# A change to a kernel

A Trainium2 kernel in Tile. Each change is traced through the code before it is run; then its result is given, and at the end why.

## The inputs

From the reference program:

~~~python
D_MODEL = 2048
BATCH = 1
SEQ = 256
DEPTH = 2
N_A_LAYERS = DEPTH // 2
N_B_LAYERS = DEPTH - N_A_LAYERS
N_META = 16
D_FF = 4 * D_MODEL
GDN_HEAD_DIM = 128
GDN_QK_HEADS = D_MODEL // 128
GDN_V_HEADS = 2 * GDN_QK_HEADS
GDN_QK_DIM = GDN_QK_HEADS * GDN_HEAD_DIM
GDN_V_DIM = GDN_V_HEADS * GDN_HEAD_DIM
GDN_CONV_DIM = 2 * GDN_QK_DIM + GDN_V_DIM
GDN_IN_DIM = GDN_CONV_DIM + GDN_V_DIM + 2 * GDN_V_HEADS
GDN_CONV_K = 4
CHUNK = 64
DIFF_HEADS = D_MODEL // 256
DIFF_QK_DIM = 128
DIFF_V_DIM = 2 * DIFF_QK_DIM
DIFF_Q_DIM = DIFF_HEADS * 2 * DIFF_QK_DIM
DIFF_KV_DIM = DIFF_Q_DIM + DIFF_HEADS * DIFF_V_DIM
ROT_DIM = DIFF_QK_DIM // 4
ROPE_THETA = 500000.0
Q_BLOCK = 128
EPS = 1e-6
kernel_name = 'yoco_gdn_diffattn_hybrid'
_drawn_inputs = setup_inputs
def setup_inputs(seed: int = 0) -> dict:
    key = jax.random.key(seed)
    ks = jax.random.split(key, 17)
    f32 = jnp.float32
    def dense(k, shape, fan_in):
        return jax.random.normal(k, shape, f32) * fan_in ** -0.5
    def gain(k, shape):
        return 1.0 + 0.05 * jax.random.normal(k, shape, f32)
    x = jax.random.normal(ks[0], (BATCH, SEQ, D_MODEL), f32)
    meta_tokens = jax.random.normal(ks[1], (N_META, D_MODEL), f32)
    norm_gains = gain(ks[2], (DEPTH, 4, D_MODEL))
    mlp_w_up = dense(ks[3], (DEPTH, D_MODEL, D_FF), D_MODEL)
    mlp_w_down = dense(ks[4], (DEPTH, D_FF, D_MODEL), D_FF)
    gdn_w_in = dense(ks[5], (N_A_LAYERS, D_MODEL, GDN_IN_DIM), D_MODEL)
    gdn_conv_w = dense(ks[6], (N_A_LAYERS, GDN_CONV_K, GDN_CONV_DIM), GDN_CONV_K)
    gdn_a_log = jnp.log(jax.random.uniform(ks[7], (N_A_LAYERS, GDN_V_HEADS), f32, 1.0, 16.0))
    dt = jnp.exp(jax.random.uniform(ks[8], (N_A_LAYERS, GDN_V_HEADS), f32,
                                    math.log(1e-3), math.log(1e-1)))
    gdn_dt_bias = dt + jnp.log(-jnp.expm1(-dt))
    gdn_o_norm = gain(ks[9], (N_A_LAYERS, GDN_HEAD_DIM))
    gdn_w_out = dense(ks[10], (N_A_LAYERS, GDN_V_DIM, D_MODEL), GDN_V_DIM)
    kv_norm = gain(ks[11], (D_MODEL,))
    w_kv = dense(ks[12], (D_MODEL, DIFF_KV_DIM), D_MODEL)
    diff_w_q = dense(ks[13], (N_B_LAYERS, D_MODEL, DIFF_Q_DIM), D_MODEL)
    diff_lambda = 0.1 * jax.random.normal(ks[14], (N_B_LAYERS, 4, DIFF_QK_DIM), f32)
    diff_subln = gain(ks[15], (N_B_LAYERS, DIFF_V_DIM))
    diff_w_o = dense(ks[16], (N_B_LAYERS, DIFF_HEADS * DIFF_V_DIM, D_MODEL), DIFF_HEADS * DIFF_V_DIM)
    return {'x': x, 'meta_tokens': meta_tokens, 'norm_gains': norm_gains,
            'mlp_w_up': mlp_w_up, 'mlp_w_down': mlp_w_down,
            'gdn_w_in': gdn_w_in, 'gdn_conv_w': gdn_conv_w, 'gdn_a_log': gdn_a_log,
            'gdn_dt_bias': gdn_dt_bias, 'gdn_o_norm': gdn_o_norm, 'gdn_w_out': gdn_w_out,
            'kv_norm': kv_norm, 'w_kv': w_kv, 'diff_w_q': diff_w_q, 'diff_lambda': diff_lambda,
            'diff_subln': diff_subln, 'diff_w_o': diff_w_o}
def setup_inputs(seed=0):
    import zlib
    import numpy as np
    out = dict(_drawn_inputs(seed))
    spreads = {}
    factors = {'diff_lambda': 14.21}
    for name, (base, spread) in spreads.items():
        noise = np.random.default_rng([zlib.crc32(name.encode()), seed]).standard_normal(out[name].shape)
        drawn = base * np.exp(spread * noise) if base else spread * noise
        out[name] = __import__('jax').numpy.asarray(drawn.astype(out[name].dtype))
    for name, factor in factors.items():
        out[name] = (out[name] * factor).astype(out[name].dtype)
    return out
~~~

## The kernel

This version passes the check below. Parts that the changes do not touch are left out, as marked.

~~~python
import heapq
import math
from contextlib import ExitStack
import concourse.bass as bass
import concourse.tile as tile
from concourse import mybir
from concourse._compat import with_exitstack
from concourse.masks import make_identity
F32 = mybir.dt.float32
F32R = mybir.dt.float32r
I32 = mybir.dt.int32
AF = mybir.ActivationFunctionType
ALU = mybir.AluOpType
AX = mybir.AxisListType
P = 128
D = 2048
KT = D // P
HD = D // 2
NM = 16
SEQ = 256
L = SEQ + NM
EPS = 1e-6
CH = [(0, 128), (128, 128), (256, 16)]
NB = 8
PSM, PSC, PSK = 4, 2, 2
HB = 4
LAG = 2
G1 = 9
GB = 4
TQ = HB * NM
HOLD = 1
QGAP = 3.0
EARLY = 3
NSQ = 2
OUTS = (2, 4, 6, 8, 10, 12, 14, 16)
WARM_OUT = {2: 1, 6: 3, 10: 3}
ONDVE_OUT = (0, 4, 8, 12, 15)
ONPE_OUT = (2, 6, 10, 14)
RING = 1
PRE = 12, KT - 2, KT - 2, KT - 1
GATES = 12.0, 8.0
SLACKST = 7.0
LEAD, CALM = 3, 5
SPLIT_AFTER = (9, 13), (15, 15)
GROUPS = (0, 2, 4, 8, 12, 16)
GROUPS_OUT = (0, 2, 4, 8, 12, 16)
EDGE, EDGE_Y, EDGE_H = 16, 384, 32
PLACE = {"x": (4, 4, 4, 0, 0), "y": (4, 0, 0, 0)}
SQ0, SQSTEP, SQEND, KVSTEP, ROWGAP = 22.5, (1.8, 1.3), (5.5, 7.0), 1.4, 4.0
ONDVE = (0, 2, 4, 6, 8, 10, 12, 14)
ASTEP = (8.0, 4.0, 7.0)
STEP7 = (2.0, 5.0, 35.0)
SLACK, UGAP, SOLVE, STEP, OTURN = 6.0, 1.2, 40.0, 3.0, 14.0
VSLACK = (6.0, 9.4, 6.6)
SQ = 2
TGAP = 2.0
WARM = (1, 5, 7)
LAMBDA_INIT = 0.8 - 0.6 * math.exp(-0.3 * 1)
NEG = -1.0e30
NOSYNC = mybir.DependencyInfo(mybir.DependencyClass.NoSync, mybir.DependencyReason.DATA)
class Flow:
    def __init__(self):
        self.now, self.n, self.heap = 0.0, 0, []
    def add(self, gen, wait=0.0):
        self.n += 1
        heapq.heappush(self.heap, (self.now + wait, self.n, gen))
        self.tick(0.0)
    def step(self):
        due, _, gen = heapq.heappop(self.heap)
        self.now = max(self.now, due)
        wait = next(gen, None)
        if wait is not None:
            self.n += 1
            heapq.heappush(self.heap, (self.now + wait, self.n, gen))
    def tick(self, dt):
        end = self.now + dt
        while self.heap and self.heap[0][0] <= end:
            self.step()
        self.now = end
    def until(self, done):
        while not done():
            self.step()
@with_exitstack
def trunk(ctx: ExitStack, tc: tile.TileContext, a):
    nc = tc.nc
    const = ctx.enter_context(tc.tile_pool(name="const", bufs=1))
    wpool = ctx.enter_context(tc.tile_pool(name="wpool", bufs=3))
    accp = ctx.enter_context(tc.tile_pool(name="accp", bufs=1))
    xpool = ctx.enter_context(tc.tile_pool(name="xpool", bufs=1))
    npool = ctx.enter_context(tc.tile_pool(name="npool", bufs=2))
    dram = ctx.enter_context(tc.tile_pool(name="dram", bufs=2, space=bass.MemoryType.DRAM))
    psm = ctx.enter_context(tc.tile_pool(name="psm", bufs=PSM, space=bass.MemoryType.PSUM))
    def rsqrt(x, tag, shape, n=P, after=None):
        y = npool.tile(shape, F32, tag=tag + "_y", name="rs_y")[:n]
        t = npool.tile(shape, F32, tag=tag + "_t", name="rs_t")[:n]
        u = npool.tile(shape, F32, tag=tag + "_u", name="rs_u")[:n]
        first = nc.vector.tensor_scalar(y.bitcast(I32), x.bitcast(I32), -0.5, 1595980000.0, ALU.mult, ALU.add)
        if after is not None:
            in_order(first, after)
        nc.vector.scalar_tensor_tensor(t, y, 0.9267013936429613, y, ALU.mult, ALU.mult)
        nc.vector.tensor_tensor(t, t, x, ALU.mult)
# ... lines 102 to 106 left out
    ring = {"held": [], "row": [], "i": 0, "pools": [wpool] * 3, "spare": [], "upper": {}}
    flow = Flow()
    halves_of, kept = {}, []
    def halves_tile(pool, tag):
        ring[tag] = ring.get(tag, -1) + 1
        o = PLACE[tag[0]][ring[tag]]
        t = pool.tile([P, 2 * KT * L + EDGE], F32R, tag=tag, name=tag)
        t = t[:, o:o + 2 * KT * L].rearrange("p (t k l) -> p t k l", t=2, k=KT)
        h, lo = t[:, 0], t[:, 1]
        halves_of[id(h)] = t
        kept.append(h)
        return h, lo
    def load_raw(src, raw=None):
        if raw is None:
            raw = wpool.tile([P, D], F32, tag="wraw", name="wraw")
        nc.sync.dma_start(raw, src)
        return raw
    def load_w(src, how=None, raw=None, slab=None):
        raw = load_raw(src, raw)
        his, los = [], []
        with tc.high_priority() if how is None else ExitStack():
            for q in range(2):
                part = raw[:, q * HD:(q + 1) * HD]
                room = ring["spare"].pop(0) if ring["spare"] else None
                if room is None:
                    pool = ring["pools"][ring["i"] % len(ring["pools"])]
                    ring["i"] += 1
                    hi = pool.tile([P, HD], F32R, tag="whi", name="whi")
                    lo = pool.tile([P, HD], F32R, tag="wlo", name="wlo")
# ... lines 136 to 139 left out
                if slab is not None:
                    in_order(upper, ring["upper"][SPLIT_AFTER[slab - LEAD][q]])
                if way == "held":
                    if ring["square"].ins.engine == upper.ins.engine:
                        in_order(upper, ring["square"])
                    ring["held"].append((lo, part, hi))
                else:
                    eng = nc.gpsimd if way == "g" else nc.vector
                    inst = eng.tensor_tensor(lo, part, hi.bitcast(F32), ALU.subtract)
                    if q == 1 and "gate" in ring:
                        in_order(inst, ring.pop("gate"))
                    if slab is not None:
                        in_order(inst, ring["lower"])
                    if way == "between":
                        in_order(inst, ring["sum"])
                        ring["between"] = inst
                his.append(hi)
                los.append(lo)
        return his, los
    def lead(src, ways, raws={}):
        return [load_w(src[i], how, raws.get(i)) for i, how in enumerate(ways)]
    def mm_ahead(slabs, xh, xl, N, name, late):
        out = [psm.tile([P, 512], F32, tag="m", name=name) for _ in slabs]
        last = warm(out[0], WARM[2], ring["psr"])
        ready, fourth, every = range(LEAD), range(LEAD, len(slabs)), range(KT)
        both = [(s, half, 0) for s in ready for half in range(2)]
        steps = (both, range(late)), (both[:-1], range(late, KT)), ([(s, 0, 0) for s in fourth], every), \
                (both[-1:], range(late, KT)), ([(s, 0, 1) for s in ready], every), \
                ([(s, half, 1 - half) for s in fourth for half in range(2)], every)
        seen = [0] * len(slabs)
        for part, ks in steps:
            for k in ks:
                q, i = divmod(k * P, HD)
                for s, half, low in part:
                    seen[s] += 1
                    one = nc.tensor.matmul(out[s][:, :N], slabs[s][half][q][:, i:i + P], (xl if low else xh)[:, k, :N],
                                           start=seen[s] == 1, stop=seen[s] == 3 * KT)
                    in_order(one, last)
                    last = one
                    flow.tick(N / 2400.0)
        ring["mm"] = last
        return out
    def mm3(ps, hi, lo, w0, xh, xl, nk, k0, N, part=slice(None), pair=True):
        both = halves_of[id(xh)] if pair and 2 * N <= 512 else None
        for k in range(nk)[part]:
            q, i = divmod((w0 + k) * P, HD)
            wh, wl = hi[q][:, i:i + P], lo[q][:, i:i + P]
            rh, rl = xh[:, k0 + k, :N], xl[:, k0 + k, :N]
            if both is not None:
                last = k == nk - 1
                if last:
                    nc.tensor.matmul(ps[:, :N], wl, rh, start=False, stop=False)
                one = nc.tensor.matmul(ps[:, :2 * N].rearrange("p (t n) -> p t n", t=2), wh, both[:, :, k0 + k, :N],
                                       start=(k == 0), stop=last)
                if not last:
                    nc.tensor.matmul(ps[:, :N], wl, rh, start=False, stop=False)
                ring["mm"] = one
            else:
                one = nc.tensor.matmul(ps[:, :N], wh, rh, start=(k == 0), stop=False)
                nc.tensor.matmul(ps[:, :N], wl, rh, start=False, stop=False)
                ring["mm"] = nc.tensor.matmul(ps[:, :N], wh, rl, start=False, stop=(k == nk - 1))
            flow.tick(3 * N / 2400.0)
    def whole(out, ps, N, pair=True, copy=None):
        if pair and 2 * N <= 512:
            (copy or nc.vector.tensor_copy)(out, ps[:, :N])
            return nc.vector.tensor_tensor(out, out, ps[:, N:2 * N], ALU.add)
        return nc.scalar.copy(out, ps[:, :N])
    def in_order(inst, last):
        tc.add_manual_dep(inst.ins, last.ins.name, NOSYNC, reason="order")
    def warm(bank, n, after):
        for _ in range(n):
            inst = nc.tensor.matmul(bank[:, 512 - P:], ident, ident, start=True, stop=True)
            in_order(inst, after)
            after = inst
        return after
    def row_tiles(name):
        return ring["rows"].tile([P, 4, L], F32, tag="rows", name=name, bufs=KT // 4)
    def row_tile(name):
        if not ring["row"]:
            t = row_tiles(name)
            ring["row"] = [t[:, i] for i in range(4)]
        return ring["row"].pop(0)
    def add_ss(ss, src, m, N, eng, bank=None, onact=False):
        if m == 0:
            ss.append(npool.tile([P, L], F32, tag="ss", name="ss", bufs=1))
            return [nc.scalar.activation(ss[0][:, :N], src, AF.Square)]
        if bank is None or m == KT - 1:
            sq = npool.tile([P, L], F32, tag="sq", name="sq", bufs=SQ)
# ... lines 228 to 231 left out
        else:
            one = nc.vector.tensor_tensor(sq[:, :N], src, src, ALU.mult)
            eng = nc.vector
        if m == KT - 1 and onact:
            return [one, nc.vector.scalar_tensor_tensor(ss[0][:, :N], ss[0][:, :N], EPS * D / P, sq[:, :N],
                                                        ALU.add, ALU.add)]
        if m == KT - 1:
            ss.append(sq)
            return [one]
        return [one, eng.tensor_tensor(ss[0][:, :N], ss[0][:, :N], sq[:, :N], ALU.add)]
    def squares(m, N, ss, acc, gi, after=None, bank=None):
        insts = add_ss(ss, acc[:, m, :N], m, N, nc.vector, bank)
        inst = insts[-1].ins
        ring["square"] = insts[0]
        if m < PRE[gi // 2]:
            nc.scalar.activation(acc[:, m, :N], acc[:, m, :N], AF.Copy, scale=gains[:, gi, m:m + 1])
        if after is not None and m > 0:
            tc.add_manual_dep(inst, after.ins.name, NOSYNC, reason="order")
    ALL, LATE = CH, CH[:2]
    def token_means(ss, at, pool, e=None, after=None, idle=None):
        n = len(at)
        pst = pool.tile([P, 512], F32, tag="s", name="pst")
        if len(ss) > 1:
            last = nc.tensor.matmul(pst[:, :n], ident, (eps if e is None else e)[:, :n], start=True, stop=False)
            if after is not None or "mm" in ring:
                in_order(last, ring["mm"] if after is None else after)
        else:
            last = ring["mm"]
        for i, part in enumerate(ss):
            if after is not None and i == len(ss) - 1:
                last = warm(idle, WARM[0], last)
            for c, (o, w) in reversed(list(enumerate(at))):
                one = nc.tensor.matmul(pst[:, c:c + 1], part[:, o + w - P:o + w], inv, start=len(ss) == 1,
                                       stop=len(ss) == 1 or (i == len(ss) - 1 and c == 0))
                in_order(one, last)
                last = one
        ring["pst"] = last
        return pst[:, :n]
    def token_rstd(x):
        return rsqrt(x, "rsn", [P, x.shape[1]], after=ring.pop("between", None))
    def new_rows(pool):
        return pool.tile([P, 512], F32, tag="s", name="psr")
    def to_rows(y, at, psr, after=None):
        if after is not None:
            after = warm(psr, WARM[1], after)
        for c, (o, w) in enumerate(at):
            ring["psr"] = one = nc.tensor.matmul(psr[:, o:o + w], y[:, c:c + 1].broadcast_to([P, P]), ident[:, P - w:],
                                                 start=True, stop=True)
            if after is not None:
                in_order(one, after)
        return psr
    def rows_copy(psr):
        r = ring["p"].tile([P, L], F32, tag="rstd", name="rstd", bufs=1)
        nc.scalar.copy(r, psr[:, :L])
        return r
    def split_scaled(hi, lo, src, g):
        nc.scalar.activation(hi, src, AF.Copy, scale=g)
        nc.vector.scalar_tensor_tensor(lo, src, g, hi.bitcast(F32), ALU.mult, ALU.subtract)
    def load_const(name, shape):
        t = const.tile(shape, F32, name=name)
        nc.sync.dma_start(t, a[name])
        return t
# ... lines 294 to 296 left out
    x0 = start.enter_context(tc.tile_pool(name="x0", bufs=1))
    v0 = start.enter_context(tc.tile_pool(name="v0", bufs=2))
    xt = x0.tile([P, KT, L], F32, name="xt")
# ... lines 300 to 302 left out
    ident = const.tile([P, P], F32, name="ident")
    make_identity(nc, ident)
    inv = const.tile([P, 1], F32, name="inv")
    nc.gpsimd.memset(inv, 1.0 / D)
    eps = const.tile([P, 5], F32, name="eps")
    nc.gpsimd.memset(eps, EPS)
    tri = const.tile([P, P], F32, name="tri")
    nc.gpsimd.memset(tri, 1.0)
    nc.gpsimd.affine_select(tri, tri, pattern=[[1, P]], base=0, channel_multiplier=-1,
                            compare_op=ALU.is_ge, fill=0.0)
    one = tri[:, P - 1:P]
    gdnc = load_const("gdnc", [P, 64, 4])
    onorm = load_const("onorm", [P, 1])
    subln = load_const("subln", [P, 2])
    abias = const.tile([P, 2, 32], F32, name="abias")
    nc.sync.dma_start(abias, a["abias"].broadcast_to([P, 2, 32]))
    xh, xl = halves_tile(xpool, "x2")
    r0 = npool.tile([P, L], F32, tag="ss", name="r0", bufs=1)
    unscaled = {}
    with tc.tile_pool(name="ps0", bufs=2, space=bass.MemoryType.PSUM) as ps0:
        ring["p"] = v0
        xg = x0.tile([P, KT, L], F32, name="xg")
        quarters = [slice(4 * i, 4 * i + 4) for i in range(4)]
        sq4 = [v0.tile([P, 4, L], F32, tag="sq4", name="sq4", bufs=4) for _ in quarters]
# ... lines 327 to 335 left out
        def plain(m, ks):
            for k in ks:
                ring["mm"] = nc.tensor.matmul(unscaled[m][:, :L], raws[m][:, k * P:(k + 1) * P], xg[:, k, :],
                                              start=(k == 0), stop=(k == KT - 1))
        for m in raws:
            unscaled[m] = psm.tile([P, 512], F32, tag="m", name="ps_in")
# ... lines 342 to 345 left out
        with tc.high_priority():
            psr = to_rows(y, ALL, new_rows(ps0))
            for i, q in enumerate(quarters):
                inst = nc.vector.tensor_tensor(xt[:, q, :], xg[:, q, :], psr[:, None, :L].broadcast_to([P, 4, L]), ALU.mult)
                if i == 2:
                    in_order(inst, ring["gate"])
                nc.scalar.copy(xh[:, q, :], xt[:, q, :])
                inst = nc.vector.tensor_tensor(xl[:, q, :], xt[:, q, :], xh[:, q, :].bitcast(F32), ALU.subtract)
                ring.setdefault("gate", inst)
            nc.scalar.copy(r0, psr[:, :L])
        plain(0, range(6, KT))
    start.close()
    nlam = const.tile([P, 1], F32, name="nlam")
    with tc.tile_pool(name="lam", bufs=1) as lp:
        lamb = lp.tile([P, 4, P], F32, name="lamb")
        nc.sync.dma_start(lamb, a["lamb"].broadcast_to([P, 4, P]))
        lt = lp.tile([P, 2, P], F32, name="lt")
        nc.vector.tensor_tensor(lt, lamb[:, 0:4:2, :], lamb[:, 1:4:2, :], ALU.mult)
        ls = lp.tile([P, 2], F32, name="ls")
# ... lines 365 to 369 left out
    new_acc = lambda: accp.tile([P, KT, L], F32, tag="acc", name="acc")
    new_room = lambda: accp.tile([P, KT * L], F32R, tag="acc", name="room")
    with ExitStack() as gctx:
        acc = gdn(gctx, tc, a, locals())
    qpool = ctx.enter_context(tc.tile_pool(name="qpool", bufs=1))
    vpool = ctx.enter_context(tc.tile_pool(name="vpool", bufs=2))
    vpool.tile([P, EDGE_H], F32, tag="edge_v", name="edge_v", bufs=1)
    ypool = ctx.enter_context(tc.tile_pool(name="ypool", bufs=1))
    gap = ctx.enter_context(tc.tile_pool(name="gap", bufs=1))
    gap.tile([P, EDGE_Y], F32, name="edge_y")
    hpool = ctx.enter_context(tc.tile_pool(name="hpool", bufs=1))
    hT = hpool.tile([P, KT, L], F32, name="hT")
    hpool.tile([P, EDGE_H], F32, name="edge_h")
    ring["p"], ring["rows"] = vpool, qpool
    pss = ctx.enter_context(tc.tile_pool(name="pss", bufs=8 - PSM, space=bass.MemoryType.PSUM))
    def new_y():
        return halves_tile(ypool, "y2")
    def wide(stack):
        pool = stack.enter_context(tc.tile_pool(name="wx", bufs=3))
        ring["pools"] = [pool, wpool]
        ring["i"] = 0
    def narrow(stack):
        ring["pools"] = [wpool] * 3
        stack.close()
    with tc.high_priority():
        for kq in range(4):
            nc.sync.dma_start(hT[:, 4 * kq:4 * kq + 4, :], a["xT"][:, 4 * kq:4 * kq + 4, :])
    def add_normed(ss, N, gi, nxt, e=None, out=None):
        with tc.high_priority():
            at = ALL if N == L else LATE
            r1 = new_rows(pss)
            y = token_rstd(token_means(ss, at, pss, e, ring["mm"], r1))
            to_rows(y, at, r1, ring["pst"])
        groups, sums = GROUPS if out is None else GROUPS_OUT, {}
        if out is not None:
            bank = new_rows(pss)
            res = xpool.tile([P, 2 * KT * L + EDGE], F32, tag="x2", name="res")
            res = res[:, :KT * N].rearrange("p (k n) -> p k n", k=KT)
            for m in ONPE_OUT:
                sums[m] = psm.tile([P, 512], F32, tag="m", name="ps_sum")[:, :N]
                in_order(nc.tensor.matmul(sums[m], ident, hT[:, m, L - N:], start=True, stop=False), ring["psr"])
        t0 = L - N
        ts = {}
        order = {}
        pre = PRE[gi // 2]
        ring["row"] = []
        def put(key, inst):
            inst = inst.ins
            if key in order:
                tc.add_manual_dep(inst, order[key].name, NOSYNC, reason="order")
            order[key] = inst
        def gained(m):
            put("a", nc.scalar.activation(acc[:, m, :N], acc[:, m, :N], AF.Copy, scale=gains[:, gi, m:m + 1]))
        def scaled(m):
            if m not in groups:
                return
            n = groups[groups.index(m) + 1] - m
            if m % 4 == 0:
                ts["tile"] = row_tiles("t_res")
            for i in range(m, m + n):
                ts[i] = ts["tile"][:, i % 4]
            put("v", nc.vector.tensor_tensor(ts["tile"][:, m % 4:m % 4 + n, :N], acc[:, m:m + n, :N],
                                             r1[:, None, :N].broadcast_to([P, n, N]), ALU.mult))
        def added(m):
            key, eng = ("v", nc.vector) if m in (ONDVE if out is None else ONDVE_OUT) else ("g", nc.gpsimd)
            h = hT[:, m, t0:]
            if m in sums:
                one = nc.tensor.matmul(sums[m], ident, ts[m][:, :N], start=False, stop=True)
                if "warm" in order:
                    in_order(one, order["warm"])
                order["warm"] = warm(bank, WARM_OUT.get(m, 0), one)
                put("a", nc.scalar.copy(res[:, m, :], sums[m]))
            else:
                put(key, eng.tensor_tensor(h if out is None else res[:, m, :], h, ts[m][:, :N], ALU.add))
            if nxt is not None:
                hi, lo, g, s0 = nxt
                if m == 0:
                    put("v", nc.vector.tensor_scalar(hi[:, m, :L - s0], hT[:, m, s0:], gains[:, g, m:m + 1], None, ALU.mult))
                else:
                    inst = ring["upper"][m] = nc.scalar.activation(hi[:, m, :L - s0], hT[:, m, s0:], AF.Copy,
                                                                   scale=gains[:, g, m:m + 1])
                    put("a", inst)
            if out is not None and m + 1 in OUTS:
                m0 = ((0,) + OUTS)[OUTS.index(m + 1)]
                nc.sync.dma_start(out[:, m0:m + 1, :], res[:, m0:m + 1, :])
        def rest(m):
            if nxt is not None:
                hi, lo, g, s0 = nxt
                inst = ring["lower"] = nc.vector.scalar_tensor_tensor(
                    lo[:, m, :L - s0], hT[:, m, s0:], gains[:, g, m:m + 1], hi[:, m, :L - s0].bitcast(F32),
                    ALU.mult, ALU.subtract)
                put("v", inst)
        for m in range(pre, KT):
            gained(m)
        held = [tuple(t[:, q * HD // 2:(q + 1) * HD // 2] for t in half) for half in ring["held"] for q in range(2)]
        ring["held"] = []
        def rest_of_weights(after=None):
            lo, part, hi = held.pop(0)
            inst = nc.vector.tensor_tensor(lo, part, hi.bitcast(F32), ALU.subtract)
            if after is not None:
                in_order(inst, after)
            put("v", inst)
        if held:
            rest_of_weights(ring["root"])
        for m in range(2 * KT):
# ... lines 475 to 479 left out
            if m == KT - 1:
                while held:
                    rest_of_weights()
        ring["last"] = order
    def stream_squares(N, then, step, adder=None):
        ss = []
        last = ring["last"]
        yield SQ0
        for m in range(KT):
            for inst in add_ss(ss, hT[:, m, L - N:], m, N, adder or nc.gpsimd, onact=True):
                if inst.ins.engine == last["a"].engine:
                    in_order(inst, ring["evicted"])
                else:
                    key = "v" if inst.ins.engine == last["v"].engine else "g"
                    tc.add_manual_dep(inst.ins, last[key].name, NOSYNC, reason="order")
# ... lines 495 to 497 left out
    def new_x():
        return halves_tile(xpool, "x2")
    def rooms(hi, lo, skip):
        hi, lo = (t[:, KT // 4:].rearrange("p k l -> p (k l)") for t in (hi, lo))
        first = KT // 4 * L + skip
        return [(hi[:, o:o + HD], lo[:, o:o + HD]) for o in (first, first + HD, skip)]
    def mlp(layer, N, xh, xl, ahead):
        at = ALL if N == L else LATE
        e = npool.tile([P, len(at)], F32, tag="eps_q2", name="eps_q2")
        NP_ = 8
        def eps_q2(ss):
            q2 = token_means(ss, at, pss)
            nc.scalar.activation(e, q2, AF.Square, scale=EPS ** 0.5)
            yield
# ... lines 512 to 514 left out
        def up(p):
            for i in range(8):
# ... lines 517 to 522 left out
                else:
# ... lines 524 to 526 left out
                    ps = psm.tile([P, 512], F32, tag="m", name="ps_up")
# ... lines 528 to 541 left out
        def down(p):
            for mq in range(8):
                hi, lo = load_w(a["w_down"][layer, p, mq])
                for j in range(2):
                    m = 2 * mq + j
                    ps = pss.tile([P, 512], F32, tag="s", name="ps_dn")
# ... lines 548 to 565 left out
    wide_raw = xpool.tile([P, 2 * KT * L + EDGE], F32, tag="x2", name="wide_raw")
# ... lines 567 to 581 left out
def gdn(ctx, tc, a, e):
    nc = tc.nc
    const, npool, dram, psm = (e[k] for k in ("const", "npool", "dram", "psm"))
    psc = ctx.enter_context(tc.tile_pool(name="psc", bufs=PSC, space=bass.MemoryType.PSUM))
    psk = ctx.enter_context(tc.tile_pool(name="psk", bufs=PSK, space=bass.MemoryType.PSUM))
    ident, one, tri, gdnc, onorm, abias = (e[k] for k in ("ident", "one", "tri", "gdnc", "onorm", "abias"))
    load_w, mm3, rsqrt, xh, xl, new_acc, ssm = (e[k] for k in ("load_w", "mm3", "rsqrt", "xh", "xl", "new_acc", "ssm"))
    squares, flow, r0 = e["squares"], e["flow"], e["r0"]
    gc = ctx.enter_context(tc.tile_pool(name="gc", bufs=1))
    unscaled = e["unscaled"]
    def proj(m):
        if m in unscaled:
            return unscaled[m]
        hi, lo = load_w(a["w_in"][m])
        ps = psm.tile([P, 512], F32, tag="m", name="ps_in")
        mm3(ps, hi, lo, 0, xh, xl, KT, 0, L)
        return ps
    gt = ctx.enter_context(tc.tile_pool(name="gt", bufs=2))
    LATE = CH[:2]
    gk = ctx.enter_context(tc.tile_pool(name="gk", bufs=4))
    def work(name):
        return gt.tile([P, HB, P], F32, tag="g1", name=name, bufs=G1)
    def gate_tile(name):
        return work(name).rearrange("p h i -> p (h i)")[:, :L]
    nat = gc.tile([P, 3, 64], F32, name="ba_nat")
    nc.vector.memset(nat[:, 2, :], 0.0)
    gnat, ngG, eG, neG, eGL, eLast = (
        gc.tile([P, 2, 3, 32] if i == 0 else [P, 3, 32], F32, name=name)
# ... lines 610 to 612 left out
    def decays(ps):
# ... lines 614 to 616 left out
        pt = psk.tile([P, 512], F32, tag="k", name="ps_ba")
# ... lines 618 to 645 left out
        pg = psk.tile([P, 512], F32, tag="k", name="ps_g")
        pgv = pg[:, 0:192].rearrange("p (k c h) -> p k c h", k=2, h=32)
        pr = psk.tile([P, 512], F32, tag="k", name="ps_gr")
# ... lines 649 to 662 left out
        G, GL = gnat[:, 0], gnat[:, 1]
# ... lines 664 to 673 left out
    G3, eG3, neG3 = (gc.tile([P, NB], F32, name=name) for name in ("G3", "eG3", "neG3"))
    beta3 = gc.tile([TQ, NB], F32, name="beta3")
    b_dram = dram.tile([NM, 32], F32, name="b_dram", bufs=1)
    g_dram = dram.tile([32, L], F32, name="g_dram", bufs=1)
    flow.add(decays(proj(96)))
    gain_h = gc.tile([P, 1], F32, name="gain_h")
    nc.vector.tensor_scalar(gain_h, onorm, 0.5, None, ALU.mult)
    DT = gc.tile([P, 2, HB, P], F32, name="DT")
    nc.vector.memset(DT, 0.0)
    DT3, R3, ov3 = (gc.tile([P, P], F32, name=name) for name in ("DT3", "R3", "ov3"))
    UA3s = [gc.tile([P, 2, TQ], F32, name="UA3%d" % i) for i in range(2)]
    for t in (DT3, R3, ov3, *UA3s):
        nc.vector.memset(t, 0.0)
    KQ3 = gc.tile([P, 2, 2 * TQ + TQ - NM], F32, name="KQ3")
    nc.vector.memset(KQ3, 0.0)
    def conv_silu(ps, m, out):
        ac = gt.tile([P, L], F32, tag="g272", name="cv_a", bufs=GB)
        x = ps
        if m in unscaled:
            x = gt.tile([P, L], F32, tag="g272", name="cv_x", bufs=GB)
# ... lines 694 to 702 left out
    def forward(na, xt):
        parts, w, n = xt.shape
        tmp = gt.tile([parts, w, n], F32, tag="fw_t", name="fw_t", bufs=1)
        for i in range(1, n):
            b = na[:, None, 0:i + 1, i].broadcast_to([parts, w, i + 1])
            nc.vector.tensor_tensor(tmp[:, :, 0:i + 1], xt[:, :, 0:i + 1], b, ALU.mult)
            nc.vector.tensor_reduce(xt[:, :, i], tmp[:, :, 0:i + 1], AX.X, ALU.add)
    def heads(t, b):
        return t[:, :, HB * b:HB * b + HB].rearrange("p c (h r) -> p c h r", r=2)
    def keys(b):
        g = {"done": False, "free": False, "laid": False, "third": False, "gates": 0, "values": 0, "chunk": 0,
             "prev": gs[-1] if gs else None}
        st = gt.tile([P, 9], F32, tag="st", name="st")
        kq = g["kq"] = gk.tile([P, 2, 2, L], F32, tag="kq", name="kq", bufs=2)
        kn = g["kn"] = gk.tile([P, 2, 2, P], F32, tag="kn", name="kn", bufs=2)
        def stats(h, t):
            yield SLACKST + (1.0 if b == 0 else 0.0)
            pk = psk.tile([P, 512], F32, tag="k", name="ps_kn")
# ... lines 721 to 724 left out
            for c, (o, n) in enumerate(LATE):
                sq = gt.tile([P, P], F32, tag="dec", name="sqk", bufs=2)
# ... lines 727 to 736 left out
    def products(b, g, st):
# ... lines 738 to 740 left out
        kc = gk.tile([P, 2, HB, NM], F32, tag="kc", name="kc", bufs=1)
# ... lines 742 to 746 left out
        pk = psk.tile([P, 512], F32, tag="k", name="ps_kn")
        nc.tensor.transpose(pk[:, :P], kc, ident)
        sq = gt.tile([P, P], F32, tag="dec", name="sqk", bufs=2)
# ... lines 750 to 752 left out
        rows = gk.tile([P, 14], F32, tag="sc_rq", name="sc_rq", bufs=2)
        rq, nk = g["rq"], g["nk"] = rows[:, 0:9], rows[:, 9:14]
        negc = gk.tile([P, 9], F32, tag="sc_nc", name="sc_nc", bufs=2)
        sup = g["sup"] = gk.tile([P, 2, 2, 2], F32, tag="sc_sup", name="sc_sup", bufs=2)
        r2 = gt.tile([P, 5], F32, tag="r2", name="r2")
# ... lines 758 to 767 left out
        gb = gt.tile([P, HB, L], F32, tag="gb", name="gb", bufs=1)
# ... lines 769 to 777 left out
        scr = dram.tile([2, HB, 8, NM, NM], F32, name="scr")
        scr3 = dram.tile([HB, NM, NM], F32, name="scr3")
        UA = g["UA"] = []
        for c, (o, n) in enumerate(CH):
            while prev and prev["chunk"] < min(c, 1):
                yield 1.0
            if c == 2:
# ... lines 785 to 788 left out
                pu = psk.tile([P, 512], F32, tag="k", name="ps_u")
                nc.tensor.matmul(pu[:, :P], kc, kc, start=True, stop=True)
                dec = gt.tile([P, P], F32, tag="dec", name="dec", bufs=2)[:TQ, :TQ]
# ... lines 792 to 799 left out
            ua = gk.tile([P, HB, 2, P], F32, tag="UA", name="UA", bufs=3)
            UA.append(ua)
            for h in range(2):
                pu = psk.tile([P, 512], F32, tag="k", name="ps_u")
                pu_v = pu[:n, 0:2 * n].rearrange("p (t i) -> p t i", t=2)
                nc.tensor.matmul(pu_v, kq[:, h, 0, o:o + n], kq[:, h, :, o:o + n], start=True, stop=True)
                for r in range(2):
                    hv = 2 * h + r
                    dec = gt.tile([P, P], F32, tag="dec", name="dec", bufs=2)
# ... lines 809 to 825 left out
    def below(ua, n):
        um = ua[:, :, 0, :].rearrange("p h (b i) -> p h b i", i=n)
        nc.gpsimd.affine_select(um, um, pattern=[[0, HB], [n, P // n], [0, n]], base=-1, channel_multiplier=-1,
                                compare_op=ALU.is_ge, fill=0.0)
    def solve(scr, scr3):
        nb = 2 * HB * 8
        na = gt.tile([nb + HB, NM, NM], F32, tag="na", name="na", bufs=1)
        xt = gt.tile([nb + HB, NM, NM], F32, tag="xt", name="xt", bufs=1)
# ... lines 834 to 840 left out
        scr2 = dram.tile([nb, NM, NM], F32, name="scr2")
        scr4 = dram.tile([HB, NM, NM], F32, name="scr4")
# ... lines 843 to 851 left out
    def values(b, g):
        nv = g["nv"] = []
        def turned(hv, vt):
# ... lines 855 to 857 left out
            if not nv:
                nv.extend(gk.tile([P, HB, P], F32, tag="nv", name="nv", bufs=2) for _ in LATE)
                nv.append(gk.tile([TQ, P], F32, tag="nv3", name="nv3", bufs=2))
            pv = psk.tile([P, 512], F32, tag="k", name="ps_v")
# ... lines 862 to 870 left out
        for hv in range(HB):
# ... lines 872 to 874 left out
            vt = gt.tile([P, L], F32, tag="vt", name="vt", bufs=2)
            conv_silu(ps, m, vt)
            if hv == 0:
                g["vc"] = gt.tile([P, HB, NM], F32, tag="vc", name="vc", bufs=2)
            nc.scalar.copy(g["vc"][:, hv], vt[:, 256:L])
            flow.add(turned(hv, vt))
    def gates(b, g):
        oT = g["oT"] = gk.tile([P, HB, L], F32, tag="oT", name="oT", bufs=LAG + 1)
        for hv in range(HB):
            ps = proj(64 + HB * b + hv)
            t = gt.tile([P, L], F32, tag="g272", name="zt", bufs=GB)
            nc.scalar.activation(t, ps[:, :L], AF.Tanh, scale=0.5)
            nc.vector.scalar_tensor_tensor(oT[:, hv], t, 1.0, ps[:, :L], ALU.add, ALU.mult)
            g["gates"] += 1
    def core(b, g):
        kq, kn, UA, nv, rq, sup = (g[k] for k in ("kq", "kn", "UA", "nv", "rq", "sup"))
        def bank(name):
            t = psc.tile([P, 512], F32, tag="c", name=name)
            return t, t.rearrange("p (h i) -> p h i", h=HB)
        def turned(c, o, n, ov):
# ... lines 895 to 897 left out
            pT = psc.tile([P, 512], F32, tag="c", name="ps_ot")
# ... lines 899 to 912 left out
        ms = gt.tile([P, 9], F32, tag="o_ms", name="o_ms")
        nc.vector.memset(ms, 1.0)
        merged = {}
        def flat(t):
            return t.rearrange("p h j -> p (h j)")
        def merge(c):
# ... lines 919 to 944 left out
            NT = work("NT")
# ... lines 946 to 950 left out
        S = None
        for c, (o, n) in enumerate(CH):
            if c == 0:
                R = nv[0]
            elif c == 1:
# ... lines 956 to 961 left out
                R = work("R")
# ... lines 963 to 967 left out
            else:
# ... lines 969 to 982 left out
                w = gt.tile([P, P], F32, tag="g3", name="w3", bufs=1)
# ... lines 984 to 991 left out
            if c < 2:
# ... lines 993 to 995 left out
                def apply(x):
                    _, pa = bank("ps_a")
                    for hv in range(HB):
                        nc.tensor.matmul(pa[:, hv], NT[:, hv], x[:, hv], start=True, stop=True)
                    return pa
# ... lines 1001 to 1026 left out
                S2 = gt.tile([P, HB, P], F32, tag="S", name="S")
# ... lines 1028 to 1033 left out
                S = S2
# ... lines 1035 to 1066 left out
    def halves(g):
# ... lines 1068 to 1070 left out
        if not kept:
            kept.append(gt.tile([P, 2 * HB * L + EDGE], F32R, tag="oh", name="ohl", bufs=1))
# ... lines 1073 to 1094 left out
    def gate_out(b, g):
# ... lines 1096 to 1099 left out
        for mq in range(4):
            hi, lo = load_w(a["w_out"][b, mq])
            for j in range(4):
                m = 4 * mq + j
                if j % 2 == 0:
                    pair = [psm.tile([P, 512], F32, tag="m", name="ps_out") for _ in range(2)]
# ... lines 1106 to 1115 left out
                        added = e["ring"]["sum"] = nc.vector.tensor_tensor(acc[:, m, :], acc[:, m, :], ps[:, :L], ALU.add)
# ... lines 1117 to 1145 left out
def attention(tc, a, e):
    nc = tc.nc
    npool, psm, pss, qpool = (e[k] for k in ("npool", "psm", "pss", "qpool"))
    ident, subln, nlam, new_y, wide, narrow, wstack = (
        e[k] for k in ("ident", "subln", "nlam", "new_y", "wide", "narrow", "wstack"))
    split_scaled, gains, hT, ring, row_tile = (e[k] for k in ("split_scaled", "gains", "hT", "ring", "row_tile"))
# ... lines 1152 to 1155 left out
    NH = 8
    W1 = NM + P
    cs = qpool.tile([32, 2, L], F32, name="cs")
    nc.sync.dma_start(cs, a["rope"])
    shuf = list(range(16, 32)) + list(range(16))
    token_means, token_rstd, to_rows, new_rows, ALL = (
        e[k] for k in ("token_means", "token_rstd", "to_rows", "new_rows", "ALL"))
    def rope(t, t0):
        n = L - t0
        sw = npool.tile([P, L], F32, tag="sq", name="sw", bufs=SQ)[0:32]
        nc.vector.stream_shuffle(sw[:, :n], t[0:32, :n], shuf)
        nc.vector.tensor_tensor(sw[:, :n], sw[:, :n], cs[:, 1, t0:], ALU.mult)
        nc.vector.tensor_tensor(t[0:32, :n], t[0:32, :n], cs[:, 0, t0:], ALU.mult)
        nc.vector.tensor_tensor(t[0:32, :n], t[0:32, :n], sw[:, :n], ALU.add)
    def project(src, xh, xl, N, slab=None):
        hi, lo = load_w(src, None if slab is None else ("v", "v"), slab=slab)
        ps = psm.tile([P, 512], F32, tag="m", name="ps_at")
        mm3(ps, hi, lo, 0, xh, xl, KT, 0, N)
        return ps
    rq = npool.tile([P, 2], F32, name="rq")
    def normed(ss):
        y = token_rstd(token_means(ss, ALL + [(NM, P)], pss))
        nc.vector.tensor_scalar(rq[:, 0:1], y[:, 3:4], P ** -0.5, None, ALU.mult)
        nc.vector.tensor_scalar(rq[:, 1:2], y[:, 2:3], P ** -0.5, None, ALU.mult)
        yield ROWGAP
        r = rows_copy(to_rows(y, ALL, new_rows(pss)))
        for k in range(KT):
            t = ring["p"].tile([P, L], F32, tag="t_kv", name="t_kv")
            nc.gpsimd.tensor_tensor(t, hT[:, k, :], r, ALU.mult)
            split_scaled(xh[:, k, :], xl[:, k, :], t, gains[:, 8, k:k + 1])
            yield KVSTEP
# ... lines 1187 to 1203 left out
    at = astack.enter_context(tc.tile_pool(name="at", bufs=2))
    mask = at.tile([P, L], F32, name="mask", bufs=1)
# ... lines 1206 to 1208 left out
    subs = at.tile([P, 2], F32, name="subs", bufs=1)
    nc.vector.tensor_scalar(subs, subln, 1.0 - LAMBDA_INIT, None, ALU.mult)
    oh, ol = new_y()
    aTs = [at.tile([P, 2, 3, P], F32R, name="aT%d" % i, bufs=1) for i in range(2)]
# ... lines 1213 to 1218 left out
    def halved(t, part, rows, src):
        nc.scalar.copy(t[:rows, 0][part], src)
        nc.vector.tensor_tensor(t[:rows, 1][part], src, t[:rows, 0][part].bitcast(F32), ALU.subtract)
    used = [0] * NH
    def head(h, kT, vn):
        yield SLACK
        for qt in range(2):
            flow.add(block(h, qt, kT, vn), qt * QGAP)
    def block(h, qt, kT, vn):
        W = W1 + P * qt
        at_ = []
        for mp in range(2):
            psc = pss.tile([P, 512], F32, tag="s", name="ps_sc")
            nc.tensor.matmul(psc[:, :W], qTs[2 * h + mp][:, qt * P:(qt + 1) * P], kT[:, mp, :W], start=True, stop=True)
            sm = at.tile([P, L], F32, tag="sm", name="sm", bufs=4)
            nc.vector.tensor_tensor(sm[:, :W], psc[:, :W], mask[:, L - W:], ALU.add)
            mx = at.tile([P, 1], F32, tag="mx", name="mx")
            nc.vector.tensor_reduce(mx, sm[:, :W], AX.X, ALU.max, negate=True)
            nc.vector.tensor_tensor(mx, mx, rq[:, qt:qt + 1], ALU.mult)
            sume = at.tile([P, 1], F32, tag="sume", name="sume")
            nc.scalar.activation(sm[:, :W], sm[:, :W], AF.Exp, scale=rq[:, qt:qt + 1], bias=mx, accum_out=sume)
            rs = at.tile([P, 1], F32, tag="rs", name="rs", bufs=4)
# ... lines 1241 to 1246 left out
        pa = pss.tile([P, 512], F32, tag="s", name="ps_at_t")
# ... lines 1248 to 1257 left out
        po = pss.tile([P, 512], F32, tag="s", name="ps_o")
# ... lines 1259 to 1263 left out
        ov = at.tile([P, 256], F32, tag="ov", name="ov")
        nc.scalar.copy(ov, po[:, :256])
        junk = at.tile([P, 256], F32, tag="junk", name="junk", bufs=1)
        ms = at.tile([P, 2], F32, tag="ms", name="ms")
# ... lines 1268 to 1272 left out
        pT = pss.tile([P, 512], F32, tag="s", name="ps_ot")
# ... lines 1274 to 1283 left out
    def turned(h, vt, vn, half):
        yield SLACK
        assert h < 2 or used[h - 2] == 2
        pv = pss.tile([P, 512], F32, tag="s", name="ps_v")
        for c, (o, n) in enumerate(CH):
            nc.tensor.transpose(pv[:n, c * P:(c + 1) * P], vt[:, o:o + n], ident)
        q = slice(half * P, (half + 1) * P)
        halved(vn, (slice(None), slice(0, 2), q), P, pv[:, 0:256].rearrange("p (c d) -> p c d", d=P))
        halved(vn, (slice(None), 2, q), NM, pv[:NM, 256:384])
    for h in range(NH):
        kT = at.tile([P, 2, L], F32, tag="kT", name="kT")
# ... lines 1295 to 1300 left out
        for half in range(2):
            ps = project(a["w_kv"][16 + 2 * h + half], xh, xl, L)
            vt = at.tile([P, L], F32, tag="vt", name="vt")
# ... lines 1304 to 1326 left out
    def product(m, part=slice(None)):
        bank = (pss, "s") if m == EARLY else (psm, "m")
        hi, lo, ps = *load_w(a["w_o"][m]), bank[0].tile([P, 512], F32, tag=bank[1], name="ps_wo")
        mm3(ps, hi, lo, 0, oh, ol, KT, 0, SEQ, part, pair=m < KT - 1)
        return hi, lo, ps
    def finish(m, opened):
        ps = opened[-1]
        ring["sum"] = whole(acc[:, m, :SEQ], ps, SEQ, m < KT - 1)
        squares(m, SEQ, ssm, acc, 5)
# ... lines 1336 to 1347 left out
def _slabs(w, kparts, per):
    import numpy as np
    K, M = w.shape
    kt = K // kparts // P
    v = w.reshape(kparts, kt, P, M // (P * per), per, P)
    return np.ascontiguousarray(v.transpose(0, 3, 2, 4, 1, 5)).reshape(kparts, M // (P * per), P, per * kt * P)
def _by_partition(v):
    import numpy as np
    v = v.reshape(v.shape[:-1] + (v.shape[-1] // P, P))
    return np.ascontiguousarray(np.moveaxis(v, -1, 0))
# ... lines 1358 to 1386 left out
def build(arrays):
    import concourse.bacc as bacc
    nc = bacc.Bacc("TRN2", target_bir_lowering=False, num_devices=1)
    args = {k: nc.dram_tensor(k, v.shape, mybir.dt.from_np(v.dtype), kind="ExternalInput").ap() for k, v in arrays.items()}
    args["out"] = nc.dram_tensor("out", (P, KT, SEQ), F32, kind="ExternalOutput").ap()
    with tile.TileContext(nc) as tc:
        trunk(tc, args)
    return nc
def kernel(**inputs):
    import numpy as np
    from concourse.bass_utils import run_bass_kernel_spmd
    arrays = layout(inputs)
    nc = build(arrays)
    r = run_bass_kernel_spmd(nc, [arrays], core_ids=[0])
    out = r.results[0]["out"]
    return np.ascontiguousarray(out.transpose(2, 1, 0)).reshape(1, SEQ, D)
~~~

## The check

Each version is built for the chip and then run in the instruction-level simulator with its race detector on. The run must end, and the outputs must be finite and agree with the reference within bounds. A version can fail by a data race, a semaphore race, a deadlock, NaN or inf, wrong values, a read of memory that it has not written, or a refusal by the build. The simulator fills memory that was never written with NaN and refuses most reads of bytes that still belong to an earlier tile. Tile gives a tile its slot at its first write; tiles of one tag take their slots in the order in which the code first writes them, while other ready work may be reordered; a deadlock over slots is found when the kernel is built. The race detector takes semaphore waits and drains, with what follows from them, as order. Queue order serves between TensorE's matmuls and transposes, except in the row-tile case below; on another engine it does not order a compute instruction's write after an earlier compute instruction's read, whatever the distance. It also counts as data races, when nothing orders them, two engines on one PSUM bank and 32-partition quadrant, reads included; two matmuls from different row tiles of one tiling mode into one bank and quadrant; and two Pool instructions in which different Q7 cores both read or both write the same 16 partitions, the cores being counted from each operand's start partition. A wait on an engine's compute instruction covers its earlier compute instructions. Most reads of SBUF or PSUM bytes last written under another tensor's name are refused, padding included.

## Change 1, to the kernel above

~~~diff
--- before.py
+++ after.py
@@ -33,9 +33,8 @@
 EARLY = 3
 NSQ = 2
 OUTS = (2, 4, 6, 8, 10, 12, 14, 16)
-WARM_OUT = {2: 1, 6: 3, 10: 3}
 ONDVE_OUT = (0, 4, 8, 12, 15)
-ONPE_OUT = (2, 6, 10, 14)
+ONPE_OUT = (1, 2, 5, 6, 9, 10, 13, 14)
 RING = 1
 PRE = 12, KT - 2, KT - 2, KT - 1
 GATES = 12.0, 8.0
@@ -402,12 +401,14 @@
             to_rows(y, at, r1, ring["pst"])
         groups, sums = GROUPS if out is None else GROUPS_OUT, {}
         if out is not None:
-            bank = new_rows(pss)
             res = xpool.tile([P, 2 * KT * L + EDGE], F32, tag="x2", name="res")
             res = res[:, :KT * N].rearrange("p (k n) -> p k n", k=KT)
             for m in ONPE_OUT:
-                sums[m] = psm.tile([P, 512], F32, tag="m", name="ps_sum")[:, :N]
-                in_order(nc.tensor.matmul(sums[m], ident, hT[:, m, L - N:], start=True, stop=False), ring["psr"])
+                if m % 2:
+                    bank = psm.tile([P, 512], F32, tag="m", name="ps_sum")
+                    both = bank.rearrange("p (k n) -> p k n", k=2)
+                    in_order(nc.tensor.matmul(both, ident, hT[:, m:m + 2, L - N:], start=True, stop=False), ring["psr"])
+                sums[m] = both
         t0 = L - N
         ts = {}
         order = {}
@@ -434,11 +435,12 @@
             key, eng = ("v", nc.vector) if m in (ONDVE if out is None else ONDVE_OUT) else ("g", nc.gpsimd)
             h = hT[:, m, t0:]
             if m in sums:
-                one = nc.tensor.matmul(sums[m], ident, ts[m][:, :N], start=False, stop=True)
-                if "warm" in order:
-                    in_order(one, order["warm"])
-                order["warm"] = warm(bank, WARM_OUT.get(m, 0), one)
-                put("a", nc.scalar.copy(res[:, m, :], sums[m]))
+                if m % 2 == 0:
+                    one = nc.tensor.matmul(sums[m], ident, ts["tile"][:, m % 4 - 1:m % 4 + 1, :N], start=False, stop=True)
+                    if "warm" in order:
+                        in_order(one, order["warm"])
+                    order["warm"] = one
+                    put("a", nc.scalar.copy(res[:, m - 1:m + 1, :], sums[m]))
             else:
                 put(key, eng.tensor_tensor(h if out is None else res[:, m, :], h, ts[m][:, :N], ALU.add))
             if nxt is not None:
~~~

### Trace

1. The diff, hunk by hunk.
- Constants: `WARM_OUT` is removed. `ONPE_OUT` becomes `(1, 2, 5, 6, 9, 10, 13, 14)`. `OUTS` and `ONDVE_OUT` are unchanged.
- Set-up in `add_normed` with `out`: the `pss` tile `bank` (tag "s") is gone. For odd m, one `psm` tile (tag "m") is made and viewed as `both`, [128, 2, 256]. One matmul adds hT[:, m:m+2] into it. `sums[m]` is `both` for the odd m and for the even m after it.
- `added`: for odd m in `sums` nothing is computed. For even m, one matmul adds `ts["tile"][:, m % 4 - 1:m % 4 + 1, :N]`, and one ScalarE copy writes `res[:, m - 1:m + 1, :]`. The warm matmuls are gone.

2. Names. `WARM_OUT` had its only printed use in the replaced line. `bank` was used by the `warm` call in `added`, also replaced. `both` is bound at m=1 before `sums[2] = both`, and each later even m follows its odd partner. No printed line uses an unbound name.

3. Shapes and bank size. The output runs with N = SEQ = 256, since `args["out"]` is (P, KT, SEQ). 512 fp32 columns split by k=2 give n=256, and 2 × 256 × 4 = 2048 bytes, exactly one bank. The Trainium skill's PSUM page limits a matmul output to one bank, so 512 columns are legal. The moving operand hT[:, m:m+2, 16:] is [128, 2, 256] with partitions from dim 0. `mm3` already uses a three-dimensional output and moving operand. Legal.

4. PSUM accumulation. Does the second matmul find its bits set? The first has `start=True` over all 512 columns and the second has `start=False` over the same 512. Dropping the warm matmuls removes only writes to another bank. The pair accumulates h + t for m-1 and m, provided the operand is right.

5. PSUM slots. Openings at m = 1, 5, 9, 13 take four tiles of tag "m" and `PSM` is 4. The old code also took four, at 2, 6, 10, 14. The count is unchanged, and the `pss` demand falls by one. Each tile is released after its copy, and the copies wait only on their matmuls. No new slot cycle is seen here.

6. The `ts["tile"]` operand. For m=2, m % 4 - 1 = 1, slice 1:3, columns for m=1 and m=2. For m=6 the slice is again 1:3 of the second tile, and for m=14 it is 1:3 of the fourth. `GROUPS_OUT` is (0, 2, 4, 8, 12, 16), so `scaled(0)` fills slots 0-1 and `scaled(2)` slots 2-3 of the same tile. The question is whether `ts["tile"]` has already been rebound by `scaled(4)` when `added(2)` runs. The old `ts[m]` was immune to this. The body of `for m in range(2 * KT)` (lines 475 to 479) is left out, so the lag between `scaled` and `added` is unseen. This stays open and is not relied on.

7. The ScalarE copy. It reads [128, 2, 256] of PSUM and writes `res[:, m-1:m+1, :]`, same shape, fp32. At m=2 it writes columns 1 and 2, at m=14 columns 13 and 14. Over the whole loop the writers of `res` are: DVE at 0, 4, 8, 12, 15; Pool at 3, 7, 11; ScalarE at (1,2), (5,6), (9,10), (13,14). All sixteen are covered in the end.

8. The reader of `res`. `if out is not None and m + 1 in OUTS:` is met at m = 1, 3, 5, ..., 15, with `m0 = ((0,) + OUTS)[OUTS.index(m + 1)]`. It is outside the `if m in sums` branch, so it still runs for odd m that computes nothing.
- m=0: `res[:, 0, :]` is written by DVE; 1 is not in `OUTS`.
- m=1: m is in `sums` and m % 2 is 1, so nothing is written. Then m+1 = 2 is in `OUTS`, m0 = 0, and `nc.sync.dma_start(out[:, 0:2, :], res[:, 0:2, :])` is traced. It reads res[:, 1, :].
- m=2: the copy into `res[:, 1:3, :]` is traced, after that read.
- m=3: Pool writes 3, and the DMA reads 2 and 3, both written.
- m=5: the DMA reads 4 and 5; 5 is written only at m=6. The same holds for 9 and 13.

9. Can Tile put the copy before the DMA? Dependencies follow the traced access history. The DMA at m=1 is traced before the copy at m=2, so the copy is a write after a read and waits for the DMA. Column 1 is therefore read before its only writer, on every schedule. With these lines, `added(2)` would have to be called before `added(1)` to undo this; `put` chains and `OUTS` starting from m0 = 0 fit ascending calls.

10. What is in those bytes? `res` is a fresh tile of tag "x2" from `xpool` with `bufs=1`. It gets its slot at its first write, in `added(0)`. The bytes of column 1 were last written under an earlier tile of that tag (`wide_raw` and the halves tiles share it). Nothing under the name `res` has written them, so the simulator refuses the DMA's read. Were it allowed, out[:, 1, :] would hold stale data, but the refusal comes first.

11. Weighing. The certain fault is the DMA at m=1 reading `res[:, 1, :]` before the paired copy at m=2. The possible rebinding of `ts["tile"]` would give wrong values, and only later. Shapes, banks and engine rules give no build refusal. The forecast is a refused read of bytes that `res` has not written.

Verdict before the run: it reads memory that it has not written, or goes out of bounds (chance of passing: 3 in 100).

### Result

The version read memory that it had not written, or went out of bounds.

~~~text
RuntimeError: Attempt to read data for sbuf tensor res_32162 (id: 3440) accessed memory that's potentially conflicting with
  - x2_24820 (line 112, id: 2643)
  - x2_25738 (line 112, id: 2760)
~~~

## Trying a fix

Steps 8 to 10 found this: res_32162 is read at column 1 before its paired copy, over bytes of x2_24820 and x2_25738 (line 112, `halves_tile`). `OUTS` must end no group between paired columns. Step 6's open `ts["tile"]` lookup is likely another ordering slip, so each column keeps its tile.

~~~diff
--- before.py
+++ after.py
@@ -33,5 +33,5 @@
 EARLY = 3
 NSQ = 2
-OUTS = (2, 4, 6, 8, 10, 12, 14, 16)
+OUTS = (3, 4, 7, 8, 11, 12, 15, 16)
 ONDVE_OUT = (0, 4, 8, 12, 15)
 ONPE_OUT = (1, 2, 5, 6, 9, 10, 13, 14)
@@ -430,4 +430,5 @@
             for i in range(m, m + n):
                 ts[i] = ts["tile"][:, i % 4]
+                ts["of", i] = ts["tile"]
             put("v", nc.vector.tensor_tensor(ts["tile"][:, m % 4:m % 4 + n, :N], acc[:, m:m + n, :N],
                                              r1[:, None, :N].broadcast_to([P, n, N]), ALU.mult))
@@ -437,5 +438,5 @@
             if m in sums:
                 if m % 2 == 0:
-                    one = nc.tensor.matmul(sums[m], ident, ts["tile"][:, m % 4 - 1:m % 4 + 1, :N], start=False, stop=True)
+                    one = nc.tensor.matmul(sums[m], ident, ts["of", m][:, m % 4 - 1:m % 4 + 1, :N], start=False, stop=True)
                     if "warm" in order:
                         in_order(one, order["warm"])
~~~

Each DMA now starts at m = 2, 3, 6, 7, 10, 11, 14 or 15, after every column it reads is written. The eight groups still cover 0 to 15 once. The tile kept per column makes the paired matmul independent of the loop's lag. PSUM slots stay at four and no space is added. The left-out loop and users of `OUTS` in unseen lines are the remaining risk, and it looks small. Chance of passing: 88 in 100.

The patched version passed the check.

The run confirms the new group ends and the paired sums in the simulator; the patched version was not run on a chip. The patch cures the fault and keeps the whole change. It gives up even output groups: three columns alternate with one, so columns 0 and 4, for example, wait for the pair behind them. Keeping `ts["of", m]` rests on a guess at the left-out loop, and no run tested it alone.

## Why change 1 failed

The rule: a slice may be sent only after the code has traced the write of every column in it. Tile takes dependencies from the traced order, so a write traced later counts as a write after the read and cannot supply it. Before the change every column was written in its own `added(m)`, ahead of the DMA.

A chip would be harmed too: by the code's order it sends old `x2` bytes as output columns 1, 5, 9 and 13 (not run).

The trace in hindsight. The forecast was right, and by the real cause. Step 8 decided it, by running the `OUTS` test at m=1 beside the copy at m=2; step 9 ruled out a rescue by scheduling, and step 10 named the shared "x2" slot.

Step 6 left the rebinding of `ts["tile"]` open because the loop body is left out. The patched version keeps a tile per column, so its pass does not settle whether the shared name was ever stale. It does bear out steps 3 to 5 on the two-column matmul, its accumulation and the four "m" tiles, in the simulator. One clause of step 5 is false: the copies do not wait only on their matmuls. `put("a", ...)` also orders each copy behind the ScalarE instruction put before it, and by step 9 the copy at m=2 waits for the DMA at m=1. Neither wait makes a slot cycle, so the step's conclusion stands. Step 9's ascending calls rested partly on left-out lines; the result agrees with them.

To carry over. When a change merges the writes of two neighbouring columns into the later loop trip, list every DMA that sends those columns and check that the code traces the write of every column in the slice before that DMA.
